# A change to a kernel

A Trainium2 kernel in raw Bass. Each change is traced through the code before it is run; then its result is given, and at the end why.

## The inputs

From the reference program:

~~~python
D_MODEL = 1024
BATCH = 1
SEQ = 1024
DEPTH = 1
HEAD_DIM = 64
BLK = 128
CONV_CH = D_MODEL // 4
CONV_K = 31
SWA_HEADS = 4
SWA_KV_HEADS = 2
SWA_WINDOW = 128
RET_HEADS = 4
RET_QK = 64
RET_V = 128
NSA_HEADS = 4
NSA_CMP_LEN = 32
NSA_CMP_STRIDE = 16
NSA_CMP_HIDDEN = 256
NSA_SLC_LEN = 64
NSA_TOPN = 8
NSA_WINDOW = 512
NSA_FORCE = 1e4
N_EXPERTS = 64
TOP_K = 6
N_GROUPS = 8
TOPK_GROUPS = 4
D_EXPERT = D_MODEL // 4
ROUTE_SCALE = 2.5
MOE_BLK = 128
N_BRANCH = 4
ALPHA = (2 * DEPTH) ** 0.25
BETA = (8 * DEPTH) ** -0.25
LN_EPS = 1e-5
NEG_INF = -1e30
IN_WIDTHS = (
    2 * CONV_CH,
    SWA_HEADS * HEAD_DIM, SWA_KV_HEADS * HEAD_DIM, SWA_KV_HEADS * HEAD_DIM,
    RET_HEADS * RET_QK, RET_HEADS * RET_QK, RET_HEADS * RET_V, RET_HEADS * RET_V,
    NSA_HEADS * HEAD_DIM,
    HEAD_DIM, HEAD_DIM, HEAD_DIM, HEAD_DIM, HEAD_DIM, HEAD_DIM,
    3 * NSA_HEADS,
    N_BRANCH * D_MODEL,
)
kernel_name = 'hybrid_conv_swa_retention_nsa_moe_deepnorm'
~~~

The reference program's inputs, by name, type and shape:

~~~text
x: float32 [1, 1024, 1024]
w_in: float32 [1, 1024, 7308]
conv_dw: float32 [1, 31, 256]
conv_db: float32 [1, 256]
conv_ln_g: float32 [1, 256]
conv_ln_b: float32 [1, 256]
swa_sink: float32 [1, 4]
ret_gn_g: float32 [1, 512]
ret_gn_b: float32 [1, 512]
nsa_pe_k: float32 [1, 32, 64]
nsa_w1_k: float32 [1, 2048, 256]
nsa_w2_k: float32 [1, 256, 64]
nsa_pe_v: float32 [1, 32, 64]
nsa_w1_v: float32 [1, 2048, 256]
nsa_w2_v: float32 [1, 256, 64]
p_conv: float32 [1, 256, 1024]
p_swa: float32 [1, 256, 1024]
p_ret: float32 [1, 512, 1024]
p_nsa: float32 [1, 256, 1024]
w_out: float32 [1, 1024, 1024]
ln1_g: float32 [1, 1024]
ln1_b: float32 [1, 1024]
router_w: float32 [1, 64, 1024]
router_b: float32 [1, 64]
moe_wg: float32 [1, 64, 1024, 256]
moe_wu: float32 [1, 64, 1024, 256]
moe_wd: float32 [1, 64, 256, 1024]
sh_wg: float32 [1, 1024, 256]
sh_wu: float32 [1, 1024, 256]
sh_wd: float32 [1, 256, 1024]
ln2_g: float32 [1, 1024]
ln2_b: float32 [1, 1024]
~~~

## The kernel

This version passes the check below. Parts that the changes do not touch are left out, as marked.

~~~python
from contextlib import ExitStack
import numpy as np
import concourse.bass as bass
from concourse import mybir
F32, F32R, I32 = mybir.dt.float32, mybir.dt.float32r, mybir.dt.int32
ALU, ACT, AX = mybir.AluOpType, mybir.ActivationFunctionType, mybir.AxisListType
P = 128
D = 1024
S = 1024
KD = D // P
NT = S // P
HALF = 512
CONV_K, CONV_C = 31, 2
DH = 64
NCMP, CMP_LEN, CMP_STRIDE, CMP_HID = 63, 32, 16, 256
NSLC, SLC = 16, 64
E, NG, TOPG, TOPK, FE = 64, 8, 4, 6, 256
EG = E // NG
ALPHA = float(2 ** 0.25)
EPS = 1e-5
ROUTE = 2.5
BIG = 1e33
NEG = -1e30
SLOPES = [2.0 ** -(i + 1) for i in range(8)]
SLOPE_SWA, SLOPE_NSA = SLOPES[:4], SLOPES[4:]
MAXB = 128
NU = NT // 2
PARTS = 3
PLAIN = KD - 2 * PARTS
IN_NAMES = ['x', 'w_in', 'conv_dw', 'conv_db', 'conv_ln_g', 'conv_ln_b', 'swa_sink', 'ret_gn_g', 'ret_gn_b',
# ... lines 31 to 33 left out
O_CONV, O_SQ, O_SK, O_SV, O_RQ, O_RK, O_RV, O_RG, O_NQ = 0, 512, 768, 896, 1024, 1280, 1536, 2048, 2560
O_KC, O_KS, O_VS, O_KW, O_VW, O_GT, O_MG = 2816, 2944, 3008, 3072, 3136, 3200, 3212
# ... lines 36 to 68 left out
def constants_moe():
# ... lines 70 to 76 left out
    out['expert1'] = np.tile(np.arange(E)[None, :] + 1.0, (P, 1))
    out['even'] = (r % 2 == 0) & (r > 0)
    out['steps'] = np.tile(np.where(np.arange(8) > 0, P * np.arange(8), -1)[None, :], (P, 1))
    out['lower'] = np.tile((np.arange(8)[None, :] < np.arange(8)[:, None]).reshape(1, -1), (P, 1))
    return {k: np.ascontiguousarray(v, dtype=np.float32) for k, v in out.items()}
def packed(tables):
    at, offs = 0, {}
    for k, v in tables.items():
        offs[k] = (at, v.shape[1])
        at += v.shape[1]
    return np.concatenate(list(tables.values()), 1), offs
# ... lines 88 to 92 left out
    def ret(p):
        return ([('ret_q', p, one(O_RQ + p * P)), ('ret_k', p, one(O_RK + p * P))]
                + [('ret_v', (p, e), one(O_RV + (2 * p + e) * P)) for e in range(2)]
                + [('ret_g', (p, e), one(O_RG + (2 * p + e) * P)) for e in range(2)])
# ... lines 97 to 105 left out
HID_STEP = 4
CHUNKS = chunk_list()
NCH = len(CHUNKS)
WHERE = {(k, i): c for c, (k, i, _) in enumerate(CHUNKS)}
def attention_pairs():
    swa = [dict(kind='swa', n=n, c=c, heads=(c, c + 2), b0=max(0, n - 1), nb=min(n + 1, 2))
           for n in range(NT) for c in range(2)]
    nsa = []
    for n in range(NT):
        for c in range(2):
            nsa.append(dict(kind='win', n=n, c=c, heads=(2 * c, 2 * c + 1), b0=max(0, n - 4), nb=min(n + 1, 5)))
            nsa.append(dict(kind='sel', n=n, c=c, heads=(2 * c, 2 * c + 1), b0=0, nb=n + 1))
    for p, pr in enumerate(swa + nsa):
        pr['p'] = p
    return swa, nsa
SWA, NSA = attention_pairs()
PAIRS = SWA + NSA
SLOTS = 6
def unit(u):
    pr = PAIRS[u // 2]
    return pr, pr['heads'][u % 2]
# ... lines 127 to 134 left out
    def adv(n):
        for _ in range(n):
            if state['q'] < last:
                items.append(('mm', state['q']))
                state['q'] += 1
    def upto(c):
        adv(max(0, 4 * c - state['q']))
    def fill(kind, *a):
        items.append(('fill', state['fill'], kind, a))
        state['fill'] += 1
# ... lines 145 to 178 left out
        def product():
            pr, blocks = waiting.pop()
            items.append(('pv', state['pv'], pr['p'], blocks))
            pr['last_pv'] = state['pv']
            state['pv'] += 1
            if pr['c'] == 1 and pr['kind'] != 'win' and blocks[-1] == pr['nb'] - 1:
                items.append(('out', pr['kind'], pr['n']))
        def both(what, k):
            for e in range(2):
                items.append((what, 2 * pairs[k]['p'] + e))
# ... lines 189 to 241 left out
SCHEDULE = schedule()
def bcast(ap, axis, n):
    ap = ap.unsqueeze(axis)
    shape = list(ap.shape)
    shape[axis] = n
    return ap.broadcast_to(shape)
class Order:
    def __init__(self, eng, sem):
        self.eng, self.sem, self.n = eng, sem, 0
    def after(self, ins):
        self.n += 1
        ins.then_inc(self.sem, 1)
        self.eng.wait_ge(self.sem, self.n)
def front(nc, d, c_ap, c_at, yt, gates, out, bias_out, y_done, half_merged, wo_in, piece_in, sem, keep):
    with ExitStack() as ctx:
        work_at = (nc.sbuf_base + 31) // 32 * 32
        def sb(name, shape, dt=F32):
            return ctx.enter_context(nc.sbuf_tensor(name, shape, dt))
        cst = sb('a_const', [P, c_ap.shape[1]])
        def const(name):
            at, width = c_at[name]
            return cst[:, at:at + width]
# ... lines 264 to 289 left out
        bank = [ctx.enter_context(nc.psum_tensor(f'a_bank{i}', [P, HALF], F32)) for i in range(8)]
        def view(region, at, *shape):
            size = int(np.prod(shape))
            ap = region[:, at:at + size]
            if len(shape) == 2:
                return ap.rearrange('p (a b) -> p a b', b=shape[1])
            if len(shape) == 3:
                return ap.rearrange('p (a b c) -> p a b c', b=shape[1], c=shape[2])
            return ap
# ... lines 299 to 301 left out
        RET = [dict(v=view(r, 0, 2, S), g=view(r, 2048, 2, S), q=view(r, 4096, S), k=view(r, 5120, S),
# ... lines 303 to 346 left out
        W = work_at
# ... lines 348 to 353 left out
        Z = lambda name, shape, kb, dt=F32R: nc.alloc_sbuf_tensor_at(name, shape, dt, offset=reg_a_at + 1024 * kb)
# ... lines 355 to 360 left out
        PIECES = [(a, b, slice(h * HALF, (h + 1) * HALF)) for h in range(2) for a, b in SPLIT]
# ... lines 362 to 366 left out
        FILLS = 1 + max(item[1] for item in SCHEDULE if item[0] == 'fill')
        TABLES_READ = NSA[4 * (NT - 1) + 2]['last_pv'] + 1
        ALL_PV = NSA[-1]['last_pv'] + 1
# ... lines 370 to 385 left out
        X_PIECES = [(0, 0, 2), (0, 2, 4), (0, 4, 6), (0, 6, 8), (1, 0, 4), (1, 4, 8)]
        def raw_total(c):
            return sum(16 * len(CHUNKS[k][2]) for k in range(c % 2, c + 1, 2))
# ... lines 389 to 392 left out
            def load(c):
                for dst, src, width in CHUNKS[c][2]:
                    sp.dma_start(w_raw[:, c % 2, :, dst:dst + width],
                                 d['w_in'][0, :, src:src + width].rearrange('(k p) n -> p k n', p=P)
                                 ).then_inc(w_in_s[c % 2], 16)
            def load_first(part):
                ks = slice(4 * part, 4 * part + 4)
                for dst, src, width in CHUNKS[0][2]:
                    sp.dma_start(w_raw[:, 0, ks, dst:dst + width],
                                 d['w_in'][0, 512 * part:512 * part + 512, src:src + width].rearrange(
                                     '(k p) n -> p k n', p=P)).then_inc(w_in_s[0] if part else w_first_in, 16)
# ... lines 404 to 419 left out
            def weights(j):
                cols = slice(j * P, (j + 1) * P)
                if j == 2:
                    sp.wait_ge(p_lo_first, 1)
                elif j > 2:
                    sp.wait_ge(p_lo_ready, j - 2)
                for (a, b), name in zip(SPLIT, ('p_conv', 'p_swa', 'p_ret', 'p_nsa')):
                    sp.dma_start(p_raw[j % 2][:, a:b, :], d[name][0, :, cols].rearrange('(c p) n -> p c n', p=P)
                                 ).then_inc(p_in[j % 2], 16)
            def gate(j, h):
                if j:
                    sp.wait_ge(half_merged, 2 * j + h - 1)
                sp.dma_start(g_sb[:, h, :, :], gates[j, :, :, h * HALF:(h + 1) * HALF].rearrange('b p s -> p b s')
                             ).then_inc(g_in[h], 16)
            def piece(i):
                a, b, cols = PIECES[i]
                sp.dma_start(y_raw(a, b, cols), yt[a:b, :, cols].rearrange('c p s -> p c s')).then_inc(piece_in[i], 16)
# ... lines 437 to 482 left out
            def split(c):
                pool.wait_ge(w_in_s[c % 2], raw_total(c))
                if c >= 2:
                    pool.wait_ge(half_done, 2 * (c - 2) + 2)
                if c == 2:
                    pool.wait_ge(w_lo_ready, 2)
                pool.tensor_copy(w_hi[:, c % 2, :, :], w_raw[:, c % 2, :, :]).then_inc(w_hi_ready, 1)
                pool.wait_ge(w_hi_ready, c + 1)
                pool.tensor_tensor(w_lo[:, c % 2, :, :], w_raw[:, c % 2, :, :], w_hi[:, c % 2, :, :].bitcast(F32),
                                   ALU.subtract).then_inc(w_lo_ready, 1)
# ... lines 493 to 533 left out
        def _(pe):
# ... lines 535 to 553 left out
            def transposes(pairs_):
                for out, in_, idn in pairs_:
                    ins = pe.transpose(out, in_, idn)
                return ins
            pe.wait_ge(ident_in, 16)
            for item in SCHEDULE:
# ... lines 560 to 591 left out
                elif what == 'ret_a':
# ... lines 593 to 595 left out
                    T, K = bank[2 + 3 * s], bank[3 + 3 * s]
# ... lines 597 to 629 left out
                elif what == 'fill':
                    f, kind, a = item[1:]
                    B = bank[6]
# ... lines 633 to 685 left out
                elif what == 'cmp_score':
# ... lines 687 to 690 left out
                    for h in range(4):
                        rows = slice(64 * (h % 2), 64 * (h % 2) + 64)
                        B = bank[2 + 2 * (n % 2) + h % 2]
# ... lines 694 to 696 left out
                elif what == 'score':
# ... lines 698 to 708 left out
                    L = pr['nb'] * P
# ... lines 710 to 758 left out
        def _(act):
# ... lines 760 to 788 left out
            for item in SCHEDULE:
# ... lines 790 to 810 left out
                elif what == 'conv_var':
                    act.wait_ge(eps_ready, 1)
                    act.wait_ge(conv_var_done, 1)
                    for h in range(2):
                        ins = act.activation(conv_r[:, h * HALF:(h + 1) * HALF], bank[4 + h][:, :], ACT.Sqrt,
                                             bias=eps[:, 0:1])
                    ins.then_inc(conv_sd, 1)
                elif what == 'conv_out':
# ... lines 819 to 830 left out
                elif what == 'ret_norm':
# ... lines 832 to 834 left out
                    act.wait_ge(ret_mv, pair + 1)
                    act.activation(o_rstd[:, :], o_mv[:, :, 1], ACT.Sqrt, bias=eps[:, 0:1]).then_inc(ret_sd, 1)
                elif what == 'fill':
                    f, kind, a = item[1:]
                    B = bank[6]
# ... lines 840 to 845 left out
                    elif kind == 'gate':
                        act.activation(gate_n[:, :, :], B[:, 0:96].rearrange('p (n g) -> p n g', n=NT), ACT.Copy, scale=0.5,
                                       bias=0.5).then_inc(fill_out, 1)
                        continue
                    elif kind == 'pe':
# ... lines 851 to 870 left out
                elif what == 'exp':
                    u = item[1]
                    (pr, h), s = unit(u), u % SLOTS
                    L = pr['nb'] * P
# ... lines 875 to 877 left out
                    if pr['kind'] == 'swa':
                        act.activation(e_sink[:, s:s + 1], sink8[:, h:h + 1], ACT.Exp, scale=0.125,
                                       bias=m_neg[:, s:s + 1])
                    act.activation(soft[s][:, 0:L], soft[s][:, 0:L], ACT.Exp, scale=0.125, bias=m_neg[:, s:s + 1],
                                   accum_out=den[:, s:s + 1]).then_inc(exp_done, 1)
                elif what == 'hidden' and item[1] == CMP_LEN - HID_STEP:
# ... lines 884 to 902 left out
            def p_high(j):
                act.wait_ge(p_in[j % 2], 64 * (j // 2 + 1))
                if j >= 2:
                    act.wait_ge(y_done, 8 * (j - 1))
                act.activation(p_hi[j % 2][:, :, :], p_raw[j % 2][:, :, :], ACT.Copy).then_inc(p_hi_ready, 1)
# ... lines 908 to 917 left out
        def _(dve):
# ... lines 919 to 922 left out
            for item in SCHEDULE:
# ... lines 924 to 997 left out
                elif what == 'ret_b':
                    pair, n = item[1:]
                    i = NT * pair + n
                    R, O = RET[pair], bank[4 + 3 * (i % 2)]
# ... lines 1002 to 1015 left out
                elif what == 'ret_norm':
                    pair = item[1]
                    R = RET[pair]
# ... lines 1019 to 1097 left out
                elif what == 'cmp_score':
# ... lines 1099 to 1105 left out
                    for h in range(4):
                        B = bank[2 + 2 * (n % 2) + h % 2]
# ... lines 1108 to 1162 left out
CMP_FILL = next(item[1] for item in SCHEDULE if item[0] == 'fill' and item[2] == 'cmp')
EARLY_LOADS = 16 * 3
SPLIT = [(0, 2), (2, 4), (4, 8), (8, 10)]
def back(nc, d, c_at, merged, w_out, work, rings_at, half_merged, wo_in, piece_in, consts_moe, x1d, acc, acc_odd, slots, x1, out, bias_out, sem):
    with ExitStack() as ctx:
        def sb(name, shape, dt=F32):
            return ctx.enter_context(nc.sbuf_tensor(name, shape, dt))
        x1_n = x1[:, 0:NT * D].rearrange('p (n d) -> p n d', d=D)
        x1_t = x1[:, NT * D + NU * D:2 * NT * D].rearrange('p (t k c) -> p t k c', t=NU, c=P)
        spare = x1[:, 2 * NT * D:2 * NT * D + 2048]
        scores = sb('scores', [P, NT, E])
        cst, rb = sb('e_const', [P, consts_moe.shape[1]]), sb('rb', [P, E])
        sh_at = (nc.sbuf_base + 31) // 32 * 32
        sh = sb('sh', [P, 6144])
        assert nc.sbuf_base == sh_at + 4 * 6144
        late_at = (nc.sbuf_base + 31) // 32 * 32
        x1_late = sb('x1_late', [P, NT - NU, KD, P])
        assert nc.sbuf_base == late_at + 4 * (NT - NU) * D
        turned_x1 = lambda t: x1_t[:, t, :, :] if t < NU else x1_late[:, t - NU, :, :]
        bank = [ctx.enter_context(nc.psum_tensor(f'e_bank{i}', [P, HALF], F32)) for i in range(8)]
        s_gu = sh[:, 0:4096].rearrange('p (k f) -> p k f', k=KD)
        s_d = sh[:, 4096:6144].rearrange('p (k n) -> p k n', k=2)
        def const(name):
            at, width = c_at[name]
            return cst[:, at:at + width]
        ident = const('ident')
        ident1 = sb('b_ident', [P, P])
        norm1 = sb('norm1', [P, 2 * D])
        g1, b1 = norm1[:, 0:D], norm1[:, D:2 * D]
        hidden, silu, u_sb = (norm1[:, 512 * i:512 * (i + 1)].rearrange('p (s f) -> p s f', s=2) for i in range(3))
        hid_t = [a.rearrange('p (j c) -> p j c', j=2) for a in (norm1[:, 1536:1792], work[:, 2048:2304])]
        n_blk, end_blk, le, ek = (norm1[:, 1792 + 64 * i:1792 + 64 * (i + 1)] for i in range(4))
# ... lines 1195 to 1242 left out
        idx, idx_out = sb('idx', [P, 2], I32), sb('idx_out', [P, 2], I32)
        rows2 = x1[:, NT * D:2 * NT * D].rearrange('p (n d) -> p n d', d=D)
        tail_t = u_sb.rearrange('p s (j c) -> p s j c', j=2)
        rstd, sd2, mv2, no_bias = sb('ln2_rstd', [P, NT]), sb('ln2_sd', [P, NT]), sb('ln2_mv', [P, NT, 2]), sb('ln2_zero', [P, 1])
        late_hidden = x1_late[:, 0, 0:2, :].rearrange('p j c -> p (j c)')
        odd_rows = x1_n[:, 0:2, :]
        e_in, s_gu_done = sem('early_in'), sem('s_gu_done')
        x_in = acc_row_in = piece_in
# ... lines 1251 to 1278 left out
        rstd_ready, centered, scaled, zero_bias = sem('rstd_ready'), sem('centered'), sem('scaled'), sem('zero_bias')
# ... lines 1280 to 1282 left out
        CREDIT = ((gu_blocks, 2), (d_blocks, 2), (h_ready, 2), (ht_done, 2), (y_act, 1), (xt_done, 1),
                  (ht_ready, 1), (so_ready, 1))
        def trips(eng):
            eng.wait_ge(tab_ready, 1)
            return eng.value_load(table[0:1, 2 * MAXB:2 * MAXB + 1], min_val=1, max_val=MAXB // 2 - 4)
        def expert_of(eng, b):
            return eng.value_load(table[0:1, bass.ds(b, 1)], min_val=0, max_val=E - 1)
        def word_of(eng, c):
            return eng.value_load(words[0:1, bass.ds(c, 1)], min_val=0, max_val=2 ** 20 - 1)
        def up_weights(slot, j):
            return w_gu[:, bass.ds(slot, 1), :, PLAIN + 2 * j:PLAIN + 2 * j + 2, :].rearrange('p a m k f -> p (a m) (k f)')
        def up_part(u):
            return u.rearrange('p m k f -> p m (k f)')
        @block.sync
        def _(sp):
            def load_up(e, s):
                for m, name in enumerate(('moe_wg', 'moe_wu')):
                    sp.dma_start(w_gu[:, s, m, :, :].rearrange('p k f -> p (k f)'),
                                 d[name][0, bass.ds(e, 1)].rearrange('a (p k) f -> p (a k f)', k=KD)
                                 ).then_inc(w_gu_in[s], 16)
            def load_down(e, s):
                sp.dma_start(w_d[:, s, :, :].rearrange('p k f -> p (k f)'),
                             d['moe_wd'][0, bass.ds(e, 1)].rearrange('a (p k) f -> p (a k f)', k=2)
                             ).then_inc(w_d_in[s], 16)
            def up_landed(s, turn):
                sp.wait_ge(w_gu_in[s], 32 * turn + 32)
                sp.sem_inc(gu_landed, 1)
            def down_landed(s, turn):
                sp.wait_ge(w_d_in[s], 16 * turn + 16)
                sp.sem_inc(d_landed, 1)
            def blocks_until(e):
                return sp.value_load(ends[0:1, bass.ds(e, 1)], min_val=0, max_val=MAXB)
            def step(k, s, turn):
                if not isinstance(k, int) or k + 3 < E:
                    sp.wait_ge(gu_blocks, blocks_until(k - 1) + 2)
                    load_up(k + 3, (s + 3) % 4)
                if not isinstance(k, int) or k + 1 < E:
                    up_landed((s + 1) % 4, turn + (s + 1) // 4)
                if not isinstance(k, int) or 2 <= k < E - 2:
                    sp.wait_ge(d_blocks, blocks_until(k - 2) + 2)
                    load_down(k + 2, (s + 2) % 4)
                down_landed(s, turn)
# ... lines 1325 to 1394 left out
            for t in range(NT):
                sp.dma_start(rows2[:, t, :], acc[t * P:(t + 1) * P, :]).then_inc(acc_row_in[t], 16)
            sp.wait_ge(scattered[1], 16 * n + 32)
            for t in range(2):
                sp.dma_start(odd_rows[:, t, :], acc_odd[t * P:(t + 1) * P, :]).then_inc(odd_in[t], 16)
            for h in range(2):
                cols = slice(h * HALF, (h + 1) * HALF)
                sp.wait_ge(last_done, h + 1)
                sp.dma_start(out[0, S - P:S, cols], rows2[:, NT - 1, cols]).then_inc(out_stored, 16)
            sp.wait_ge(out_stored, 32)
            sp.wait_ge(out_added, 16 * (NT - 1))
        @block.gpsimd
        def _(pool):
            def gather(s, blk):
                pool.wait_ge(idx_ready, blk + 1)
                if not isinstance(blk, int) or blk >= 2:
                    pool.wait_ge(xt_done, blk)
                pool.sem_inc(gathers, 1)
                pool.indirect_dma_start(out=x_g[:, s, :], out_offset=None, in_=x1d[:, :],
                                        in_offset=bass.IndirectOffsetOnAxis(ap=idx[:, s:s + 1], axis=0),
                                        bounds_check=S - 1, oob_is_err=False).then_inc(gathered[s], 16)
            def merged_low(t):
                pool.wait_ge(m_hi_ready, t + 1)
                cols = slice(t * P, (t + 1) * P)
                for part in (1, 0) if t else (1,):
                    ks = slice(4 * part, 4 * part + 4)
                    ins = pool.tensor_tensor(m_lo[:, ks, cols], merged[:, ks, cols], m_hi[part][:, t % 2, :, :].bitcast(F32),
                                             ALU.subtract)
                ins.then_inc(m_lo_ready, 1)
# ... lines 1424 to 1438 left out
            def place_rows(n):
                pool.wait_ge(placed, n + 1)
                for i in range(TOPK):
                    pool.indirect_dma_start(out=slots[:, :],
                                            out_offset=bass.IndirectOffsetOnAxis(ap=place[:, n, i:i + 1], axis=0),
                                            in_=entry[:, n, i, :], in_offset=None, bounds_check=S * E - 1,
                                            oob_is_err=False).then_inc(slots_put, 16)
# ... lines 1446 to 1461 left out
            def body(b, s, i, ahead=True):
                if ahead:
                    gather(s, b + 4)
                pool.wait_ge(y_act, b + 2)
                pool.wait_ge(so_ready, b + 2)
                pool.wait_ge(scattered[s], 16 * i + 16)
                pool.sem_inc(gathers, 1)
                pool.indirect_dma_start(out=(acc, acc_odd)[s][:, :], out_offset=bass.IndirectOffsetOnAxis(ap=idx_out[:, s:s + 1], axis=0),
                                        in_=y_out[:, s, :], in_offset=None, bounds_check=S - 1, oob_is_err=False,
                                        compute_op=ALU.add
                                        ).then_inc(scattered[s], 16)
# ... lines 1473 to 1482 left out
            for t in range(2, NT):
                pool.wait_ge(acc_row_in[t], 48)
                if t == NU:
                    pool.wait_ge(s_y, NU + 1)
                pool.dma_start(out=rows2[:, t, :], in_=acc_odd[t * P:(t + 1) * P, :], accum_op=ALU.add).then_inc(odd_in[t], 16)
            pool.wait_ge(bias_out, 16 * (NT - 1))
            for t in range(NT - 1):
                pool.wait_ge(scaled, t + 1)
                pool.dma_start(out=out[0, t * P:(t + 1) * P, :], in_=rows2[:, t, :], accum_op=ALU.add).then_inc(out_added, 16)
        @block.tensor
        def _(pe):
# ... lines 1494 to 1528 left out
            def shared_up(t, part=None):
                s = t % 2
                if t >= 2 and part != 1:
                    pe.wait_ge(s_silu, t - 1)
                for k in range(KD) if part is None else range(4 * part, 4 * part + 4):
                    ins = pe.matmul(bank[s][:, :], turned_x1(t)[:, k, :], (s_gu if t <= NU else tail_gu)[:, k, :], start=k == 0,
                                    stop=k == KD - 1)
                if part != 0:
                    ins.then_inc(s_gu_done, 1)
            def shared_turn(t):
                pe.wait_ge(s_h, t + 1)
                if t:
                    pe.wait_ge(s_ht_out, t)
                for j in range(2):
                    ins = pe.transpose(bank[4][:, j * P:(j + 1) * P], hidden[:, t % 2, j * P:(j + 1) * P], ident)
                ins.then_inc(s_ht, 1)
            def shared_down(t):
                if t:
                    pe.wait_ge(s_y, t)
                pe.wait_ge(s_ht_out, t + 1)
                for h in range(2):
                    for j in range(2):
                        ins = pe.matmul(bank[2 + h][:, :], hid_t[t % 2][:, j, :], s_d[:, j, h * HALF:(h + 1) * HALF],
                                        start=j == 0, stop=j == 1)
                ins.then_inc(s_down, 1)
            def turn(blk, s, count):
                pe.wait_ge(gathered[s], count)
                if not isinstance(blk, int) or blk >= 1:
                    pe.wait_ge(xgt_ready, blk)
                for k in range(KD):
                    ins = pe.transpose(bank[4 + k // 4][:, (k % 4) * P:(k % 4 + 1) * P],
                                       x_g[:, s, :].rearrange('p (c k) -> p k c', k=KD)[:, k, :], ident)
                ins.then_inc(xt_done, 1)
# ... lines 1562 to 1583 left out
            def down(b, s):
                pe.wait_ge(d_lo_ready, 2 * b + 2)
                pe.wait_ge(ht_ready, b + 2)
                pe.wait_ge(y_act, b + 1)
                for h in range(2):
                    cols = slice(h * HALF, (h + 1) * HALF)
                    for j in range(2):
                        for i, (x, w) in enumerate(((h_hi, d_hi), (h_hi, d_lo), (h_lo, d_hi))):
                            ins = pe.matmul(bank[2 + h][:, :], x[:, j, :], w[:, j, cols], start=j == 0 and i == 0,
                                            stop=j == 1 and i == 2)
                ins.then_inc(d_blocks, 1)
            def counts(n):
                pe.wait_ge(mask_done, n + 1)
                if n:
                    pe.wait_ge(key_read, n)
                o = bank[7][:, n * E:(n + 1) * E]
                ins = pe.matmul(o, const('before'), mask[:, n, :], start=True, stop=n == 0)
                if n:
                    ins = pe.matmul(o, const('ones'), run[:, n - 1, :], start=False, stop=True)
                if n == NT - 1:
                    ins = pe.matmul(bank[5][:, 0:E], const('ones'), run[:, n, :], start=True, stop=True)
                ins.then_inc(counted, 1)
            def router(t):
                pe.wait_ge(r_ready, 1)
                pe.wait_ge(x1_t_out, t + 1)
                if t:
                    pe.wait_ge(scored, t)
                for k in range(KD):
                    ins = pe.matmul(bank[6][:, t * E:(t + 1) * E], turned_x1(t)[:, k, :], r_t[:, k, :],
                                    start=k == 0, stop=k == KD - 1)
                ins.then_inc(router_done, 1)
            def turn_x1(t):
                pe.wait_ge(x1_done, t + 1)
                if t:
                    pe.wait_ge(x1_t_out, t)
                for k in range(KD):
                    ins = pe.transpose(bank[4 + k // 4][:, (k % 4) * P:(k % 4 + 1) * P], x1_n[:, t, k * P:(k + 1) * P],
                                       ident1[:, :])
                ins.then_inc(x1_tr, 1)
            def blocks():
                pe.wait_ge(ek_done, 1)
                for i in range(2):
                    pe.matmul(bank[5][0:1, i * MAXB:(i + 1) * MAXB], ek[:, i:i + 1], ident, start=True, stop=True)
                pe.matmul(bank[5][0:1, 2 * MAXB:2 * MAXB + 1], ek[:, 2:3], const('ones')[:, 0:1], start=True,
                          stop=True).then_inc(tab_done, 1)
            def tail_turn(t):
                pe.wait_ge(s_h, t + 1)
                rows = late_hidden if t == NU else hidden[:, t % 2, :]
                for j in range(2):
                    ins = pe.transpose(bank[7 - t % 2][:, j * P:(j + 1) * P], rows[:, j * P:(j + 1) * P], ident)
                ins.then_inc(s_ht, 1)
            def tail_down(t):
                pe.wait_ge(s_ht_out, t + 1)
                if t >= NU + 2:
                    pe.wait_ge(s_y, t - 1)
                for h in range(2):
                    for j in range(2):
                        ins = pe.matmul(bank[4 - 2 * (t % 2) + h][:, :], tail_t[:, t % 2, j, :],
                                        tail_d[:, j, h * HALF:(h + 1) * HALF], start=j == 0, stop=j == 1)
                ins.then_inc(s_down, 1)
# ... lines 1644 to 1726 left out
        def _(act):
            def turned(blk, s):
                act.wait_ge(xt_done, blk + 2)
                act.wait_ge(gu_blocks, blk + 1)
                high = x_gt if isinstance(blk, int) and blk == 0 else x_hi
                act.activation(x_gt[:, s, 0:PLAIN, :], bank[4][:, 0:PLAIN * P].rearrange('p (k c) -> p k c', c=P), ACT.Copy)
                act.activation(high[:, s, PLAIN:4, :], bank[4][:, PLAIN * P:].rearrange('p (k c) -> p k c', c=P), ACT.Copy)
                act.activation(high[:, s, 4:8, :], bank[5][:, :].rearrange('p (k c) -> p k c', k=4), ACT.Copy
                               ).then_inc(xgt_ready, 1)
            def up_high(slot, j):
                act.activation(up_part(u_hi[j]), up_weights(slot, j), ACT.Copy).then_inc(u_hi_ready, 1)
            def gated(blk, s):
                act.wait_ge(gu_blocks, blk + 3)
                act.wait_ge(h_ready, blk + 1)
                act.activation(silu[:, s, :], bank[s][:, 0:FE], ACT.Silu).then_inc(sg_ready, 1)
            def x1_turned(t):
                act.wait_ge(x1_tr, t + 1)
                for h in range(2):
                    ins = act.activation(turned_x1(t)[:, 4 * h:4 * h + 4, :],
                                         bank[4 + h][:, :].rearrange('p (k c) -> p k c', k=4), ACT.Copy)
                ins.then_inc(x1_t_out, 1)
            def scored_rows(t):
                act.wait_ge(router_done, t + 1)
                act.activation(scores[:, t, :], bank[6][:, t * E:(t + 1) * E], ACT.Sigmoid).then_inc(scored, 1)
            def shared_gated(t):
                s = t % 2
                act.wait_ge(s_gu_done, t + 1)
                if t >= 2:
                    act.wait_ge(s_h, t - 1)
                act.activation(silu[:, s, :], bank[s][:, 0:FE], ACT.Silu)
                act.activation(u_sb[:, s, :], bank[s][:, FE:2 * FE], ACT.Copy).then_inc(s_silu, 1)
            def merged_high(t):
                if t >= 2:
                    act.wait_ge(mix_done, t - 1)
                for part in (1, 0) if t else (1,):
                    ins = act.activation(m_hi[part][:, t % 2, :, :], merged[:, 4 * part:4 * part + 4, t * P:(t + 1) * P], ACT.Copy)
                ins.then_inc(m_hi_ready, 1)
# ... lines 1764 to 1770 left out
                    merged_high(1)
            act.wait_ge(r_tr, 1)
            act.activation(r_t[:, :, :], bank[7][:, :].rearrange('p (k e) -> p k e', e=E), ACT.Copy).then_inc(r_ready, 1)
            act.wait_ge(eps_set, 1)
            for t in range(NT):
                act.wait_ge(x_in[t], 32)
                act.activation(x1_n[:, t, :], x1_n[:, t, :], ACT.Copy, scale=ALPHA).then_inc(xa_ready, 1)
                if t:
                    x1_turned(t - 1)
                if 2 <= t < NT - 1:
                    scored_rows(t - 2)
                act.wait_ge(mv_done, t + 1)
                act.activation(sd[:, t % 2:t % 2 + 1], mv[:, t % 2, 1:2], ACT.Sqrt, bias=eps[:, 0:1]).then_inc(sd_done, 1)
                if t + 2 < NT:
                    merged_high(t + 2)
            scored_rows(NT - 3)
            scored_rows(NT - 2)
            x1_turned(NT - 1)
            scored_rows(NT - 1)
            act.wait_ge(x1_done, NT)
            shared_gated(0)
            act.wait_ge(x1_stored, 16 * NT)
            for t in range(NU):
                s = t % 2
                act.wait_ge(s_ht, t + 1)
                if t >= 2:
                    act.wait_ge(s_down, t - 1)
                act.activation(hid_t[t % 2], bank[4][:, 0:2 * P].rearrange('p (j c) -> p j c', j=2), ACT.Copy
                               ).then_inc(s_ht_out, 1)
                if t + 1 < NU:
                    shared_gated(t + 1)
                for i in range(NU, NT) if t == 0 else ():
                    act.activation(x1_n[:, i, :], x1_n[:, i, :], ACT.Copy, scale=ALPHA).then_inc(x_scaled, 1)
                if t >= 2:
                    act.wait_ge(acc_in[s], 16 * (t // 2))
                act.activation(s_row[:, s, :], x1_n[:, t, :], ACT.Copy, scale=ALPHA)
                act.wait_ge(s_down, t + 1)
                for h in range(2):
                    ins = act.activation(s_acc[:, s, h * HALF:(h + 1) * HALF], bank[2 + h][:, :], ACT.Copy)
                ins.then_inc(s_y, 1)
            shared_gated(NU)
            turned(0, 0)
            n = trips(act)
            e_one = expert_of(act, 1)
            act.wait_ge(s_acc_ready, NU)
            act.wait_ge(gu_landed, e_one + 1)
            for j in range(PARTS):
                up_high(e_one & 3, j)
            act.wait_ge(s_h, NU + 1)
            gated(0, 0)
            def tail_gated(t):
                act.wait_ge(s_gu_done, t + 1)
                act.activation(silu[:, t % 2, :], bank[t % 2][:, 0:FE], ACT.Silu).then_inc(s_silu, 1)
            def tail_turned(t):
                act.wait_ge(s_ht, t + 1)
                act.activation(tail_t[:, t % 2, :, :], bank[7 - t % 2][:, 0:2 * P].rearrange(
                    'p (j c) -> p j c', j=2), ACT.Copy).then_inc(s_ht_out, 1)
            def down_high(b, e):
                act.wait_ge(d_landed, e + 1)
                act.wait_ge(d_blocks, b + 2)
                for j in range(2):
                    act.activation(d_hi[:, j, :], w_d[:, bass.ds(e & 3, 1), j, :].rearrange('p a f -> p (a f)'), ACT.Copy
                                   ).then_inc(d_hi_ready, 1)
            def body(b, s, i, ahead1=True, ahead=True):
                w = word_of(act, b)
                down_high(b, w & 63)
                act.wait_ge(ht_done, b + 3)
                act.activation(h_hi, bank[6][:, 0:2 * P].rearrange('p (j c) -> p j c', j=2), ACT.Copy
                               ).then_inc(h_hi_ready, 1)
                if ahead1:
                    gated(b + 1, 1 - s)
                else:
                    tail_turned(NU)
                    tail_gated(NU + 1)
                if ahead:
                    act.wait_ge(gu_landed, ((w >> 10) & 63) + 1)
                    up_high((w >> 10) & 3, 0)
                    turned(b + 2, s)
                    for j in range(1, PARTS):
                        up_high((w >> 10) & 3, j)
                act.wait_ge(d_blocks, b + 3)
                act.wait_ge(scattered[s], 16 * i + 16)
                act.activation(y_out[:, s, 0:HALF], bank[2][:, :], ACT.Copy)
                act.activation(y_out[:, s, HALF:D], bank[3][:, :], ACT.Copy).then_inc(y_act, 1)
            act.wait_ge(words_ready, 1)
            turned(1, 1)
            with act.Fori(0, n) as i:
                for s in range(2):
                    body(2 * i + s, s, i)
            body(2 * n, 0, n, ahead=False)
            body(2 * n + 1, 1, n, ahead1=False, ahead=False)
            def deviation(a, b):
                act.wait_ge(mv_done2, b)
                act.activation(sd2[:, a:b], mv2[:, a:b, 1], ACT.Sqrt, bias=eps[:, 0:1]).then_inc(sd_done2, b - a)
            def normal(t, cols=slice(0, D)):
                act.wait_ge(centered, t + 1)
                act.wait_ge(rstd_ready, t + 1)
                act.activation(rows2[:, t, cols], rows2[:, t, cols], ACT.Identity, scale=rstd[:, t:t + 1],
                               bias=no_bias[:, 0:1]).then_inc(scaled, 1)
            act.wait_ge(zero_bias, 1)
            tail_gated(6)
            tail_turned(5)
            act.wait_ge(s_h, NU + 2)
            tail_gated(7)
            deviation(0, 2)
            normal(0)
            act.wait_ge(s_down, NU + 1)
            tail_turned(6)
            normal(1)
            deviation(2, 4)
            normal(2)
            act.wait_ge(s_down, NU + 2)
            tail_turned(7)
            normal(3)
            deviation(4, 6)
            normal(4)
            normal(5)
            deviation(6, 7)
            normal(6)
            deviation(7, 8)
            for h in range(2):
                normal(7, slice(h * HALF, (h + 1) * HALF))
        @block.vector
        def _(dve):
            order = Order(dve, d_order)
            X = order.after
            dve.memset(eps[:, :], EPS).then_inc(eps_set, 1)
            dve.memset(no_bias[:, :], 0.0).then_inc(zero_bias, 1)
            dve.memset(cand[:, E:E + 2], 1e30)
            dve.memset(gs[:, NG:12], 1e30)
            def normed1(t):
                s, row = t % 2, x1_n[:, t, :]
                dve.wait_ge(mix_done, t + 1)
                dve.wait_ge(xa_ready, t + 1)
                for h in range(2):
                    cols = slice(h * HALF, (h + 1) * HALF)
                    ins = dve.scalar_tensor_tensor(row[:, cols], bank[2 * s + h][:, :], 0.5, row[:, cols], ALU.mult, ALU.add)
                ins.then_inc(pre_read, 1)
                dve.wait_ge(pre_read, t + 1)
                for h in range(2):
                    ins = dve.bn_stats(stats[:, s, h, :], row[:, h * HALF:(h + 1) * HALF])
                X(ins)
                dve.bn_aggr(mv[:, s, :], stats[:, s, :, :]).then_inc(mv_done, 1)
                dve.wait_ge(mv_done, t + 1)
                X(dve.scalar_tensor_tensor(row, row, mv[:, s, 0:1], g1, ALU.subtract, ALU.mult))
                dve.wait_ge(sd_done, t + 1)
                X(dve.reciprocal(sd[:, s:s + 1], sd[:, s:s + 1]))
                dve.scalar_tensor_tensor(row, row, sd[:, s:s + 1], b1, ALU.mult, ALU.add).then_inc(x1_done, 1)
            def chosen(n):
                dve.wait_ge(scored, n + 1)
                X(dve.tensor_tensor(biased, scores[:, n, :], rb[:, :], ALU.add))
                t3 = t8.rearrange('p (g h) -> p g h', g=NG)
                for g in range(NG):
                    ins = dve.max(t3[:, g, :], biased[:, g * EG:(g + 1) * EG])
                X(ins)
                X(dve.tensor_tensor(gs[:, 0:NG], t3[:, :, 0], t3[:, :, 1], ALU.add))
                X(dve.max(top_g, gs[:, 0:NG]))
                X(dve.memset(top_g[:, TOPG:8], 1e30))
                X(dve.match_replace(cut_g, top_g, gs, -3e38))
                X(dve.tensor_scalar(cut_g[:, 0:NG], cut_g[:, 0:NG], -3e38, NEG, ALU.is_gt, ALU.mult))
                X(dve.tensor_tensor(cand[:, 0:E].rearrange('p (g h) -> p g h', g=NG),
                                    biased.rearrange('p (g h) -> p g h', g=NG), bcast(cut_g[:, 0:NG], 2, EG), ALU.add))
                X(dve.max(top, cand[:, 0:E]))
                X(dve.memset(top[:, TOPK:8], 1e30))
                X(dve.match_replace(cut, top, cand, -3e38))
                X(dve.tensor_scalar(mask[:, n, :], cut[:, 0:E], -3e38, None, ALU.is_equal))
                if n:
                    dve.tensor_tensor(run[:, n, :], run[:, n - 1, :], mask[:, n, :], ALU.add).then_inc(mask_done, 1)
                else:
                    dve.tensor_copy(run[:, 0, :], mask[:, 0, :]).then_inc(mask_done, 1)
                dve.wait_ge(mask_done, n + 1)
            def put(n):
                dve.wait_ge(counted, n + 1)
                dve.scalar_tensor_tensor(key, bank[7][:, n * E:(n + 1) * E], float(E), const('expert1'), ALU.mult, ALU.add
                                         ).then_inc(key_read, 1)
                dve.wait_ge(key_read, n + 1)
                X(dve.tensor_tensor(key, key, mask[:, n, :], ALU.mult))
                X(dve.max(key_top, key))
                X(dve.tensor_tensor(picked, bcast(key, 1, TOPK), bcast(key_top[:, 0:TOPK], 2, E), ALU.is_equal))
                X(dve.tensor_tensor(picked, picked, bcast(scores[:, n, :], 1, TOPK), ALU.mult))
                X(dve.reduce_sum(gate6, picked, AX.X))
                X(dve.reduce_sum(g_sum, gate6, AX.X))
                X(dve.reciprocal(g_sum, g_sum))
                dve.tensor_scalar(place[:, n, :], key_top[:, 0:TOPK], -1.0, None, ALU.add)
                dve.tensor_scalar(entry[:, n, :, 1].bitcast(F32), gate6, g_sum, ROUTE, ALU.mult, ALU.mult).then_inc(placed, 1)
            dve.wait_ge(half_merged, 2 * KD)
            for part in (1, 0):
                if part == 0:
                    dve.wait_ge(w_out_read, 1)
                for k in range(4):
                    dve.wait_ge(wo_hi_ready, 4 * (1 - part) + k + 1)
                    dve.tensor_tensor(wo_lo[:, 4 * part + k, :], w_out[:, 4 * part + k, :], wo_hi[part][:, k, :].bitcast(F32),
                                      ALU.subtract).then_inc(wo_lo_ready, 1)
            dve.wait_ge(ln_in, 32)
            for t in range(NT):
                normed1(t)
                if t == 1:
                    dve.wait_ge(e_in, EARLY_LOADS)
                    dve.tensor_copy(entry[:, :, :, 0], bcast(const('token'), 2, TOPK))
                if t >= 3:
                    put(t - 3)
                if t >= 2:
                    chosen(t - 2)
            def shared_hidden(t):
                s = t % 2
                dve.wait_ge(s_silu, t + 1)
                if t >= 2:
                    dve.wait_ge(s_ht, t - 1)
                dve.tensor_tensor(hidden[:, s, :], silu[:, s, :], u_sb[:, s, :], ALU.mult).then_inc(s_h, 1)
            def shared_sum(t):
                s = t % 2
                dve.wait_ge(s_y, t + 1)
                dve.tensor_tensor(s_acc[:, s, :], s_acc[:, s, :], s_row[:, s, :], ALU.add).then_inc(s_acc_ready, 1)
# ... lines 1984 to 2012 left out
            def slot_word(column, slot):
                return slots_sb[:, bass.ds(slot.with_bounds(min_val=0, max_val=(NT + 1) * E - 1), 1), column:column + 1].rearrange(
                    'p a w -> p (a w)')
            def take_idx(blk, s, slot):
                if not isinstance(blk, int) or blk >= 2:
                    dve.wait_ge(xt_done, blk)
                dve.tensor_copy(idx[:, s:s + 1], slot_word(0, slot)).then_inc(idx_ready, 1)
            def take_gate(blk, s, slot):
                if not isinstance(blk, int) or blk >= 2:
                    dve.wait_ge(h_ready, blk + 1)
                dve.tensor_copy(row_gate[:, s:s + 1], slot_word(1, slot).bitcast(F32)).then_inc(gate_ready, 1)
            def hide(blk, s):
                dve.wait_ge(sg_ready, blk + 1)
                dve.wait_ge(ht_done, blk + 1)
                dve.wait_ge(gate_ready, blk + 1)
                dve.scalar_tensor_tensor(hidden[:, s, :], bank[s][:, FE:2 * FE], row_gate[:, s:s + 1], silu[:, s, :],
                                         ALU.mult, ALU.mult).then_inc(h_ready, 1)
            def up_low(blk, slot, j):
                dve.wait_ge(u_hi_ready, PARTS * (blk - 1) + j + 1)
                dve.tensor_tensor(up_part(u_lo[j]), up_weights(slot, j), up_part(u_hi[j]).bitcast(F32),
                                  ALU.subtract).then_inc(u_lo_dve, 1)
            def row_low(blk, s):
                dve.wait_ge(xgt_ready, blk + 1)
                dve.tensor_tensor(x_lo4[:, :, :], bank[4][:, PLAIN * P:].rearrange('p (k c) -> p k c', c=P),
                                  x_hi[:, s, PLAIN:4, :].bitcast(F32), ALU.subtract)
                dve.tensor_tensor(x_lo[:, :, :], bank[5][:, :].rearrange('p (k c) -> p k c', k=4),
                                  x_hi[:, s, 4:8, :].bitcast(F32), ALU.subtract).then_inc(u_lo_dve, 1)
            def down_low(b, slot):
                for j in range(2):
                    dve.wait_ge(d_hi_ready, 2 * b + j + 1)
                    dve.tensor_tensor(d_lo[:, j, :], w_d[:, bass.ds(slot, 1), j, :].rearrange('p a f -> p (a f)'),
                                      d_hi[:, j, :].bitcast(F32), ALU.subtract).then_inc(d_lo_ready, 1)
                dve.wait_ge(h_hi_ready, b + 1)
                dve.tensor_tensor(h_lo, bank[6][:, 0:2 * P].rearrange('p (j c) -> p j c', j=2), h_hi.bitcast(F32),
                                  ALU.subtract).then_inc(ht_ready, 1)
            def body(b, s, i, ahead1=True, ahead=True):
                w = word_of(dve, b)
                if ahead:
                    v = word_of(dve, b + 1) >> 10
                    u = word_of(dve, b + 2) >> 10
                down_low(b, w & 3)
                if ahead1:
                    hide(b + 1, 1 - s)
                if ahead:
                    take_gate(b + 3, 1 - s, v)
                    take_idx(b + 4, s, u)
                    up_low(b + 2, (w >> 10) & 3, 0)
                    row_low(b + 2, s)
                    for j in range(1, PARTS):
                        up_low(b + 2, (w >> 10) & 3, j)
                dve.wait_ge(scattered[s], 16 * i + 16)
                dve.tensor_copy(idx_out[:, s:s + 1], slot_word(0, w & 1023)).then_inc(so_ready, 1)
            X(dve.tensor_copy(table_f, bank[5][0:1, 0:2 * MAXB]))
            L = MAXB - 2
            dve.scalar_tensor_tensor(words[:, :], table_f[:, MAXB + 2:2 * MAXB], 1024.0, table_f[:, MAXB:MAXB + L], ALU.mult,
                                     ALU.add).then_inc(words_ready, 1)
            shared_hidden(3)
            shared_sum(1)
            dve.wait_ge(words_ready, 1)
            w = word_of(dve, 0)
            v = word_of(dve, 1)
            dve.wait_ge(slots_in, 16)
            for k, slot in enumerate((w & 1023, v & 1023)):
                take_idx(k, k, slot)
            shared_sum(2)
            for k, slot in enumerate((w & 1023, v & 1023)):
                take_gate(k, k, slot)
            shared_sum(3)
            take_idx(2, 0, w >> 10)
            dve.wait_ge(s_silu, NU + 1)
            dve.tensor_tensor(late_hidden, silu[:, 0, :], u_sb[:, 0, :], ALU.mult).then_inc(s_h, 1)
            dve.wait_ge(zero_in, 16 * NT + 32)
            for k in range(2):
                dve.wait_ge(scattered[k], 16)
            up_low(1, v & 3, 0)
            hide(0, 0)
            take_gate(2, 0, w >> 10)
            take_idx(3, 1, v >> 10)
            row_low(1, 1)
            for j in range(1, PARTS):
                up_low(1, v & 3, j)
            with dve.Fori(0, n) as i:
                for s in range(2):
                    body(2 * i + s, s, i)
            def tail_hidden(t):
                dve.wait_ge(s_silu, t + 1)
                dve.tensor_tensor(hidden[:, t % 2, :], bank[t % 2][:, FE:2 * FE], silu[:, t % 2, :], ALU.mult
                                  ).then_inc(s_h, 1)
            body(2 * n, 0, n, ahead=False)
            body(2 * n + 1, 1, n, ahead1=False, ahead=False)
            dve.wait_ge(ht_done, 2 * n + 4)
            tail_hidden(5)
            tail_hidden(6)
            def joined(t):
                dve.wait_ge(acc_row_in[t], 48)
                if t != NU:
                    dve.wait_ge(odd_in[t], 16)
                dve.wait_ge(s_down, t + 1)
                for h in range(2):
                    cols = slice(h * HALF, (h + 1) * HALF)
                    ins = dve.tensor_tensor(rows2[:, t, cols], rows2[:, t, cols], bank[4 - 2 * (t % 2) + h][:, :], ALU.add)
                ins.then_inc(s_y, 1)
                dve.wait_ge(s_y, t + 1)
            def statistics(t):
                s = t % 2
                dve.wait_ge(odd_in[t], 16)
                for h in range(2):
                    ins = dve.bn_stats(stats[:, s, h, :], rows2[:, t, h * HALF:(h + 1) * HALF])
                X(ins)
                dve.bn_aggr(mv2[:, t, :], stats[:, s, :, :]).then_inc(mv_done2, 1)
                dve.wait_ge(mv_done2, t + 1)
            def center(t):
                dve.scalar_tensor_tensor(rows2[:, t, :], rows2[:, t, :], mv2[:, t, 0:1], g2, ALU.subtract, ALU.mult
                                         ).then_inc(centered, 1)
            def inverse(a, b):
                dve.wait_ge(sd_done2, b)
                dve.reciprocal(rstd[:, a:b], sd2[:, a:b]).then_inc(rstd_ready, b - a)
            joined(4)
            for t in range(2):
                dve.wait_ge(acc_row_in[t], 48)
                dve.wait_ge(odd_in[t], 16)
                X(dve.tensor_tensor(rows2[:, t, :], rows2[:, t, :], odd_rows[:, t, :], ALU.add))
                statistics(t)
            dve.wait_ge(s_ht, NU + 2)
            tail_hidden(7)
            dve.wait_ge(ln_in2, 32)
            center(0)
            statistics(2)
            inverse(0, 2)
            center(1)
            statistics(3)
            center(2)
            center(3)
            statistics(4)
            inverse(2, 4)
            joined(5)
            statistics(5)
            center(4)
            center(5)
            inverse(4, 6)
            joined(6)
            statistics(6)
            center(6)
            joined(7)
            inverse(6, 7)
            statistics(7)
            center(7)
            inverse(7, 8)
            for h in range(2):
                cols = slice(h * HALF, (h + 1) * HALF)
                dve.wait_ge(scaled, NT + h)
                dve.tensor_tensor(rows2[:, NT - 1, cols], rows2[:, NT - 1, cols], b2[:, cols], ALU.add).then_inc(last_done, 1)
def program(nc, d, consts, c_at, consts_moe, e_at, out):
    yt = nc.dram_tensor('yt', (10, P, S), F32, kind='Internal').ap()
    gates = nc.dram_tensor('gates', (KD, 4, P, S), F32, kind='Internal').ap()
    x1d = nc.dram_tensor('x1d', (S + P, D), F32, kind='Internal').ap()
    acc, acc_odd = (nc.dram_tensor(k, (S + P, D), F32, kind='Internal').ap() for k in ('acc', 'acc_odd'))
    slots = nc.dram_tensor('slots', (S * E, 2), I32, kind='Internal').ap()
    with ExitStack() as ctx:
        def sem(name):
            return ctx.enter_context(nc.semaphore(name))
        d = dict(d, ident=consts_moe[:, e_at['ident'][0]:e_at['ident'][0] + P])
        used = []
        def sem_mixers(name):
            used.append(nc.alloc_semaphore(name=name))
            return used[-1]
        bias_out = sem('bias_out')
        y_done, half_merged, wo_in, piece_in = sem('y_done'), sem('half_merged'), sem('wo_in'), [sem(f'piece_in{i}') for i in range(8)]
        work = front(nc, d, consts, c_at, yt, gates, out, bias_out, y_done, half_merged, wo_in, piece_in, sem_mixers, sem)
        for i in range(2):
            rings_at = (nc.sbuf_base + 31) // 32 * 32
            ctx.enter_context(nc.sbuf_tensor(f'held{i}', [P, KD * S], F32))
        merged, w_out = (w.rearrange('p (k s) -> p k s', k=KD) for w in work)
        assert nc.sbuf_base == rings_at + 4 * KD * S
        x1 = ctx.enter_context(nc.sbuf_tensor('x1', [P, 2 * KD * S + 2048], F32))
        nc.clear_and_free_semaphores(used)
        nc.all_engine_barrier()
        back(nc, d, e_at, merged, w_out, work[0], rings_at, half_merged, wo_in, piece_in, consts_moe, x1d, acc, acc_odd, slots, x1, out, bias_out, sem)
def kernel(**inputs):
    import concourse.bacc as bacc
    from concourse.bass_utils import run_bass_kernel_spmd
    nc = bacc.Bacc('TRN2', target_bir_lowering=False, num_devices=1)
    (c_tab, c_at), (e_tab, e_at) = packed(constants()), packed(constants_moe())
    arrays = {f'in_{k}': np.ascontiguousarray(inputs[k]) for k in IN_NAMES}
    arrays['in_tables'], arrays['in_tables_moe'] = c_tab, e_tab
    aps = {k: nc.dram_tensor(k, v.shape, mybir.dt.from_np(v.dtype), kind='ExternalInput').ap() for k, v in arrays.items()}
    out = nc.dram_tensor('out_0', (1, S, D), F32, kind='ExternalOutput').ap()
    program(nc, {k: aps[f'in_{k}'] for k in IN_NAMES}, aps['in_tables'], c_at, aps['in_tables_moe'], e_at, out)
    got = run_bass_kernel_spmd(nc, [arrays], core_ids=[0])
    return got.results[0]['out_0']
~~~

## The check

Each version is built for the chip and then run in the instruction-level simulator with its race detector on. The run must end, and the outputs must be finite and agree with the reference within bounds. A version can fail by a data race, a semaphore race, a deadlock, NaN or inf, wrong values, a read of memory that it has not written, or a refusal by the build. The simulator fills memory that was never written with NaN and refuses most reads of bytes that still belong to an earlier tile.

## Change 1, to the kernel above

~~~diff
--- before.py
+++ after.py
@@ -1868,6 +1868,7 @@
                 act.activation(rows2[:, t, cols], rows2[:, t, cols], ACT.Identity, scale=rstd[:, t:t + 1],
                                bias=no_bias[:, 0:1]).then_inc(scaled, 1)
             act.wait_ge(zero_bias, 1)
+            act.activation(u_sb[:, 0, :], x1_late[:, 0, 0:2, :].rearrange('p j c -> p (j c)'), ACT.Square, bias=no_bias[:, 0:1], accum_out=rstd[:, 5:6])
             tail_gated(6)
             tail_turned(5)
             act.wait_ge(s_h, NU + 2)
@@ -2131,7 +2132,7 @@
             for t in range(2):
                 dve.wait_ge(acc_row_in[t], 48)
                 dve.wait_ge(odd_in[t], 16)
-                X(dve.tensor_tensor(rows2[:, t, :], rows2[:, t, :], odd_rows[:, t, :], ALU.add))
+                X(dve.scalar_tensor_tensor(rows2[:, t, :], rows2[:, t, :], 1.0, odd_rows[:, t, :], ALU.mult, ALU.add, accum_out=rstd[:, 6 + t:7 + t]))
                 statistics(t)
             dve.wait_ge(s_ht, NU + 2)
             tail_hidden(7)
~~~

### Trace

1. The hunks.
- Hunk 1 adds one ScalarE `ACT.Square` in `back`, after `act.wait_ge(zero_bias, 1)` and before `tail_gated(6)`. It reads `x1_late[:, 0, 0:2, :]` (the bytes of `late_hidden`) and `no_bias`. It writes `u_sb[:, 0, :]` and, as accumulator output, `rstd[:, 5:6]`. It has no wait and no increment of its own.
- Hunk 2 replaces the VectorE add of `rows2[:, t, :]` and `odd_rows[:, t, :]`, t = 0, 1, by a `scalar_tensor_tensor` with scalar 1.0 and an accumulator output into `rstd[:, 6:7]` and `rstd[:, 7:8]`. It stays wrapped in `X`.

2. Shapes and operands. `u_sb[:, 0, :]` is `norm1[:, 1024:1280]`, 256 fp32 per partition. The input is 2 × 128 = 256. All operands are fp32 SBUF starting at partition 0. `rstd` is `[P, 8]`, so columns 5, 6 and 7 are in bounds. No memory is added.

3. Reads of the Square. `no_bias` is written by the memset that increments `zero_bias`, waited for on the line above. `late_hidden` is written by VectorE with the fifth `s_h` increment, and ScalarE has passed `act.wait_ge(s_h, NU + 1)` before its loop. Both reads are ordered behind their writers.

4. Who else uses `u_sb[:, 0, :]`? `tail_t = u_sb.rearrange(...)`, so `tail_t[:, 0]` is the same 256 columns. With NU = 4, the last body, `body(2 * n + 1, 1, n, ahead1=False, ahead=False)`, runs `tail_turned(NU)`. That call writes `tail_t[:, 0]` from `bank[7]` and increments `s_ht_out` to 5. TensorE's `tail_down(4)` waits `s_ht_out >= 5` and reads `tail_t[:, 0, j, :]` as the stationary operand of four matmuls into `bank[4]` and `bank[5]`, then increments `s_down` to 5.

5. Is that read finished before the Square writes? The printed code marks the point where the slot is free: `act.wait_ge(s_down, NU + 1)` stands directly before `tail_turned(6)`, the next write to `tail_t[:, 0]`. The Square is issued five calls and one wait earlier than that line. The ScalarE waits between `tail_turned(4)` and the Square are these:
- `s_gu_done >= 6`
- `d_blocks >= 2n + 4`
- `scattered[1] >= 16n + 16`
- `zero_bias >= 1`

None of them is on `s_down`. The last earlier `s_down` wait was `t + 1 = 4` in the shared loop.

6. Could those waits cover `tail_down(4)` through TensorE order? The Trainium skill, "TensorE: Matmul & The Clock Gate", states that matmuls start and end in program order. The `d_blocks` wait would therefore cover it if `tail_down(4)` stood before `down(2n + 1)` on TensorE. That sequence is in the left-out lines 1644 to 1726. The printed lines give this much: `joined(4)` reads `bank[4]` and `bank[5]` while the last `down` uses `bank[2]` and `bank[3]`, so either order is possible. The explicit `s_down` wait before `tail_turned(6)` is the only printed guard of this slot, and the Square does not have it. On the printed lines, the ScalarE write and the TensorE read of `norm1[:, 1024:1280]` are unordered. If the Square lands first, row tile 4 gets squared hidden values in place of the transposed ones.

7. The later write `tail_turned(6)` to the same bytes. It follows the Square on ScalarE after the Sqrt of `deviation(0, 2)`, `normal(0)` and several waits. `tail_gated(7)` and `normal(0)` come later in a queue that the Trainium skill, "PSUM — Partial Sum Buffer", calls strict FIFO. `tail_down(6)` reads only after `s_ht_out >= 7`, so slot 0 holds the right data for tile 6.

8. `rstd[:, 5]`. The real writer is `inverse(4, 6)` on VectorE, behind `dve.wait_ge(sd_done2, 6)`. That count is reached by `deviation(4, 6)`, issued on ScalarE well after the Square: 2, then 4, then 6. `normal(5)` reads after `rstd_ready >= 6`. The stray value is overwritten before any use.

9. Hunk 2 by trips. For t = 0, `rows2[:, 0] * 1.0 + odd_rows[:, 0]` equals the old sum, and the accumulator goes to column 6. For t = 1 it goes to column 7. `X` makes VectorE wait for completion before `statistics(t)`. `inverse(6, 7)` and `inverse(7, 8)` rewrite those columns later. `normal(6)` waits `rstd_ready >= 7`, and both halves of `normal(7)` wait for 8. Both tensor inputs start in quadrant 0. No semaphore count changes, since each `X` still increments once.

10. Weighing. Hunk 2 keeps its values and its order, and the three `rstd` columns are rewritten before they are read. The one open access is the Square's write to `u_sb[:, 0, :]`. It falls between `tail_turned(4)` and the `s_down >= 5` wait that releases the slot, against TensorE's read in `tail_down(4)`. A wrong row tile 4 would only follow from that overlap, and the detector meets the unordered pair first. The forecast is a data race on `norm1`, with the left-out TensorE order as the remaining doubt.

Verdict before the run: it fails with a data race (chance of passing: 22 in 100).

### Result

The version failed with a data race.

~~~text
RaceCondition: Single-core race (core 0)
WRITE(norm1) without proper synchronization with prior op READ(norm1) which is PE instruction #8311, but this WRITE is only synchronized with PE instructions through #8308.
Prior Instruction I-11808 :  PE Matmult out=[dt.float32@e_bank5_set:[[512, 128], [1, 512]]] in=[dt.float32@w_gu_9812_set+4608:[[16384, 128], [1, 512]], dt.float32@norm1_set+1024:[[2048, 128], [1, 128]]] start_tensor_calc=True stop_tensor_calc=False tile_size=(128, 128) tile_position=(0, 0) 
Current Instruction I-12367 : ACT Activation wait:S[zero_bias]>=1 out=[dt.float32@norm1_set+1024:[[2048, 128], [1, 256]], dt.float32@ln2_rstd_set+5:[[8, 128], [1, 1]]] in=[dt.float32@x1_late_set:[[4096, 128], [1, 256]], dt.float32@ln2_zero_set:[[1, 128], [1, 1]], 1, 0] func=ActivationFunctionType.Square 
~~~

## Trying a fix

Steps 5 and 6 found it: PE #8311, writing `e_bank5`, is `tail_down(4)` reading `tail_t[:, 0]` at `norm1` +1024; ACT I-12367 is the Square, ordered only through PE #8308. The repair supplies the missing `s_down >= 5` wait before that write.

~~~diff
--- before.py
+++ after.py
@@ -1869,4 +1869,5 @@
                                bias=no_bias[:, 0:1]).then_inc(scaled, 1)
             act.wait_ge(zero_bias, 1)
+            act.wait_ge(s_down, NU + 1)
             act.activation(u_sb[:, 0, :], x1_late[:, 0, 0:2, :].rearrange('p j c -> p (j c)'), ACT.Square, bias=no_bias[:, 0:1], accum_out=rstd[:, 5:6])
             tail_gated(6)
~~~

The fifth `s_down` increment follows all four matmuls of `tail_down(4)`, so the Square then writes a free slot. The new risk is a deadlock if that increment needed a later ScalarE step; its printed wait, `s_ht_out >= 5`, is met by the earlier `tail_turned(4)`, and #8308 likely stands directly before those matmuls. A hidden second fault could lie in the accumulator outputs, but `inverse` rewrites those columns before use. Passing is likely. Chance of passing: 88 in 100.

The patched version passed the check.

The pass confirms that the `s_down` wait cures the fault and that the run still ends; the patched version was not run on a chip. The calls after the Square on ScalarE, `tail_gated(6)` and `tail_turned(5)` first, now stand behind that wait too. The forecast's placing of #8308 directly before the matmuls was a guess at left-out lines. Hunk 2 was not tested alone.

## Why change 1 failed

The rule comes from the code: `tail_t = u_sb.rearrange(...)` gives one buffer two names, and a slot of it may be rewritten only after TensorE's last read of the old contents. Before the change, the next writer stood behind `act.wait_ge(s_down, NU + 1)`.

A chip would be exposed too. The Trainium skill, "Trainium Architecture — The Big Picture", states that engines run independently unless a semaphore orders them, so squared values could enter row tile 4 of the output (not run).

The trace in hindsight. The forecast was right. Steps 4 and 5 decided it: the alias, and the four ScalarE waits after `tail_turned(4)`, none on `s_down`.

Step 6 rested on the left-out TensorE sequence. The message settles that doubt: the order known to ScalarE stops short of the read, so the `d_blocks` wait does not cover `tail_down(4)`. Step 6 was wrong that the explicit `s_down` wait is the only printed guard of the slot: `deviation(0, 2)` waits for `mv_done2 >= 2`, which VectorE reaches only after `joined(4)` has waited for `s_down >= 5`. That guard also comes after the Square, so the verdict does not change. Step 3's count of the fifth `s_h` increment also rested partly on left-out calls of `shared_hidden`. The `rstd` writes and the VectorE `scalar_tensor_tensor` of steps 8 and 9 stand unchanged in the patched version.

To carry over. When an added instruction needs a scratch output, look up every other name for those bytes. Find the last read of the old contents there, and check that some wait orders the new write after it, and that the next real write still comes after the new one.
